# A change to a kernel

A Trainium2 kernel in Tile. Each change is traced through the code before it is run; then its result is given, and at the end why.

## The inputs

From the reference program:

~~~python
D_MODEL = 1024
BATCH = 1
SEQ = 512
DEPTH = 1
DEC_BATCH = 8
DEC_SEQ = 4
PAST_LEN = 1024
PAGE_SIZE = 128
A_HEADS = 8
A_HEAD_DIM = 64
A_WIDTH = A_HEADS * A_HEAD_DIM
B_HEADS = 4
B_KEY_DIM = 128
B_VAL_DIM = 128
B_KEY_WIDTH = B_HEADS * B_KEY_DIM
B_WIDTH = B_HEADS * B_VAL_DIM
MIX_WIDTH = A_WIDTH + B_WIDTH
PROJ_SPLITS = (A_WIDTH, A_WIDTH, A_WIDTH, B_KEY_WIDTH, B_KEY_WIDTH, B_WIDTH, B_WIDTH)
IN_WIDTH = 3 * A_WIDTH + 2 * B_KEY_WIDTH + 2 * B_WIDTH
MOBA_BLOCK = 256
MOBA_TOPK = 3
Q_CHUNK = 64
HG_CHUNK = 16
N_BUCKETS = 32
REL_MAX_DIST = 4096
D_FF = 2816
NORM_EPS = 1e-6
NEG_INF = -1e30
kernel_name = 'hymba_moba_hgrn2_macaron_step'
_drawn_inputs = setup_inputs
def setup_inputs(seed: int = 0) -> dict:
    key = jax.random.key(seed)
    ks = jax.random.split(key, 24)
    n_pages = PAST_LEN // PAGE_SIZE
    n_used = DEC_BATCH * n_pages
    n_phys = n_used + n_used // 4
    def nrm(k, shape, scale):
        return scale * jax.random.normal(k, shape, jnp.float32)
    def gain(k, shape):
        return 1.0 + 0.02 * jax.random.normal(k, shape, jnp.float32)
    page_table = jax.random.permutation(ks[5], n_phys)[:n_used].reshape(DEC_BATCH, n_pages).astype(jnp.int32)
    return {
        'x_prompt': nrm(ks[0], (BATCH, SEQ, D_MODEL), 1.0),
        'x_sample': nrm(ks[1], (DEC_BATCH, DEC_SEQ, D_MODEL), 1.0),
        'cache_k': nrm(ks[2], (DEPTH, n_phys, PAGE_SIZE, A_HEADS, A_HEAD_DIM), 1.0),
        'cache_v': nrm(ks[3], (DEPTH, n_phys, PAGE_SIZE, A_HEADS, A_HEAD_DIM), 1.0),
        'state_hgrn': nrm(ks[4], (DEPTH, DEC_BATCH, B_HEADS, B_KEY_DIM, B_VAL_DIM), 0.5),
        'page_table': page_table,
        'rel_bias_table': nrm(ks[6], (N_BUCKETS, A_HEADS), 0.5),
        'lb_logits': nrm(ks[7], (DEPTH + 1, B_KEY_WIDTH), 1.0),
        'ffn1_norm': gain(ks[8], (DEPTH, D_MODEL)),
        'ffn1_gate': nrm(ks[9], (DEPTH, D_MODEL, D_FF), D_MODEL ** -0.5),
        'ffn1_up': nrm(ks[10], (DEPTH, D_MODEL, D_FF), D_MODEL ** -0.5),
        'ffn1_down': nrm(ks[11], (DEPTH, D_FF, D_MODEL), D_FF ** -0.5),
        'mix_norm': gain(ks[12], (DEPTH, D_MODEL)),
        'w_in': nrm(ks[13], (DEPTH, D_MODEL, IN_WIDTH), D_MODEL ** -0.5),
        'q_norm': gain(ks[14], (DEPTH, A_HEAD_DIM)),
        'k_norm': gain(ks[15], (DEPTH, A_HEAD_DIM)),
        'hgrn_out_norm': gain(ks[16], (DEPTH, B_WIDTH)),
        'w_out': nrm(ks[17], (DEPTH, MIX_WIDTH, D_MODEL), MIX_WIDTH ** -0.5),
        'ffn2_norm': gain(ks[18], (DEPTH, D_MODEL)),
        'ffn2_gate': nrm(ks[19], (DEPTH, D_MODEL, D_FF), D_MODEL ** -0.5),
        'ffn2_up': nrm(ks[20], (DEPTH, D_MODEL, D_FF), D_MODEL ** -0.5),
        'ffn2_down': nrm(ks[21], (DEPTH, D_FF, D_MODEL), D_FF ** -0.5),
    }
def setup_inputs(seed=0):
    import zlib
    import numpy as np
    out = dict(_drawn_inputs(seed))
    spreads = {}
    factors = {'ffn1_norm': 6.325,
     'q_norm': 200.0,
     'k_norm': 26.833,
     'hgrn_out_norm': 159.987,
     'ffn2_norm': 26.22,
     'rel_bias_table': 57.36,
     'cache_k': 3.148,
     'cache_v': 3.152}
    for name, (base, spread) in spreads.items():
        noise = np.random.default_rng([zlib.crc32(name.encode()), seed]).standard_normal(out[name].shape)
        drawn = base * np.exp(spread * noise) if base else spread * noise
        out[name] = __import__('jax').numpy.asarray(drawn.astype(out[name].dtype))
    for name, factor in factors.items():
        out[name] = (out[name] * factor).astype(out[name].dtype)
    return out
~~~

## The kernel

This version passes the check below. Parts that the changes do not touch are left out, as marked.

~~~python
from contextlib import ExitStack
import numpy as np
import concourse.bacc as bacc
import concourse.bass as bass
import concourse.tile as tile
from concourse import mybir
from concourse.bass_utils import run_bass_kernel_spmd
F32 = mybir.dt.float32
F32R = mybir.dt.float32r
I32 = mybir.dt.int32
U8 = mybir.dt.uint8
AF = mybir.ActivationFunctionType
ALU = mybir.AluOpType
AX = mybir.AxisListType
PSUM = bass.MemoryType.PSUM
DRAM = bass.MemoryType.DRAM
D = 1024
KD = D // 128
SEQ = 512
DB = 8
DS = 4
NS = DB * DS
T = SEQ + NS
HT = T // 2
FF = 2816
NFF = FF // 128
FGROUPS = ((0, 8), (8, 8), (16, 6))
AW = 512
HEADS = 8
HD = 64
BH = 4
PAST = 1024
PAGE = 128
NPHYS = 80
EPS = 1e-6
NEG = -1e30
SCALE = HD ** -0.5
COLS = {"qa": 0, "ka": 512, "va": 1024, "qb": 1536, "fb": 2048, "ib": 2560, "gb": 3072}
BUCKET_STARTS = (16, 23, 32, 46, 64, 91, 128, 182, 256, 363, 512, 725, 1024)
RLEN = 1155
RTOP = 1027
RWIN = 639
MAGIC = 1597463007.0
NZ = 4
OVER = 0.0027
MANUAL = True
PRIO = {"head": 4, "prompt": 1, "rest": 2, "score": 0}
IN_ORDER = [(n, int(j)) for n, j in (x.split(":") for x in (
# ... lines 49 to 78 left out
class Engine:
    BASE = {"dve": 0.07, "act": 0.1, "pool": 0.15}
    ELEM = {"dve": 1.04e-3, "act": 0.83e-3, "pool": 2.0e-3}
    def __init__(self, order, part, real):
        self.order, self.part, self.real = order, part, real
    @staticmethod
    def tensors(args, kw):
        for x in list(args) + list(kw.values()):
            t = getattr(x, "tensor", x)
            if hasattr(t, "name") and hasattr(x, "shape"):
                yield t.name
    @staticmethod
    def free(ap):
        n = 1
        for d in ap.shape[1:]:
            n *= d
        return n
    def __getattr__(self, op):
        real = getattr(self.real, op)
        def call(*args, **kw):
            r = real(*args, **kw)
            names = list(self.tensors(args, kw))
            if op == "dma_start":
                self.order.dma(self.part, 4 * args[1].shape[0] * self.free(args[1]), names)
            elif op == "indirect_dma_start":
                self.order.dma(self.part, 4 * args[0].shape[0] * self.free(args[0]),
                               names + [args[3].ap.tensor.name], 1.0)
            else:
                self.order.spend(self.part, self.cost(op, args, kw), names, op)
            return r
# ... lines 109 to 124 left out
class Order:
    def __init__(self):
        self.free = dict.fromkeys(("pe", "dve", "act", "pool", "sp", "dma"), 0.0)
        self.written, self.touched, self.slots = {}, {}, {}
        self.t = 0.0
        self.count = 0
        self.chains = []
    def arrival(self, tile):
        self.t = max(self.t, self.written.get(tile.tensor.name, 0.0))
    def born(self, pool, tag, bufs, name):
        q = self.slots.setdefault((id(pool), tag), [])
        if len(q) == bufs:
            old = q.pop(0)
            self.written[name] = self.touched[name] = self.touched.get(old, 0.0)
        q.append(name)
    def start(self, part, names):
        s = self.free[part]
        for i, n in enumerate(names):
            t = self.touched.get(n, 0.0) if i == 0 else self.written.get(n, 0.0)
            s = max(s, t + 0.1)
        return s
# ... lines 146 to 163 left out
    def dma(self, part, size, names, cost=0.06):
        s = self.start(part, names)
        self.free[part] = s + cost
        e = max(self.free["dma"], s + cost + 1.5) + size / 330e3
        self.free["dma"] = e
        for n in names:
            self.touched[n] = max(e, self.touched.get(n, 0.0))
        self.written[names[0]] = e + 0.3
    def spawn(self, gen, prio=0):
        self.count += 1
        c = {"gen": gen, "ready": self.t, "prio": prio, "wait": None, "n": self.count}
        self.chains.append(c)
    def step(self, c):
        self.t = c["ready"]
        try:
            c["wait"] = next(c["gen"])
        except StopIteration:
            self.chains.remove(c)
        c["ready"] = self.t
    def run(self, backbone):
        wait, done = None, False
        def able(c):
            return c["wait"] is None or c["wait"]()
        while not done or self.chains:
            now = self.free["pe"]
            ready = [c for c in self.chains if able(c)]
            due = [c for c in ready if c["ready"] <= now]
            if due:
                self.step(min(due, key=lambda c: (c["prio"], c["n"])))
            elif not done and (wait is None or wait()):
                self.t = 0.0
                try:
                    wait = next(backbone)
                except StopIteration:
                    done = True
            else:
                assert ready, "every chain waits for another"
                c = min(ready, key=lambda c: c["ready"])
                self.free["pe"] = max(now, c["ready"])
                self.step(c)
class Core:
    def __init__(self, nc, order):
        self.tensor = Engine(order, "pe", nc.tensor)
        self.vector = Engine(order, "dve", nc.vector)
        self.scalar = Engine(order, "act", nc.scalar)
        self.gpsimd = Engine(order, "pool", nc.gpsimd)
        self.sync = Engine(order, "sp", nc.sync)
        self.allow_non_contiguous_dma = nc.allow_non_contiguous_dma
class Build:
    def __init__(self, tc, a, o, ctx):
        self.tc, self.a, self.o, self.ctx = tc, a, o, ctx
        self.order = Order()
        self.nc = Core(tc.nc, self.order)
        self.n = 0
    def tl(self, pool, shape, tag, dt=F32, bufs=1):
        self.n += 1
        t = pool.tile(list(shape), dt, name=f"{tag}_{self.n}", tag=tag, bufs=bufs)
        self.order.born(pool, tag, bufs, t.name)
        return t
    def mm2(self):
        return self.tl(self.ps, [128, 2, 512], "mm", bufs=2)
    def sm(self):
        return self.tl(self.ps, [128, 512], "sm", bufs=4)
    @staticmethod
    def halves(x):
        return x.rearrange("p (h t) -> p h t", h=2)
    @staticmethod
    def tiles(x):
        return x.rearrange("p (i c) -> p i c", i=4)
    def weight_blocks(self):
        a, out = self.a, []
        def block(m, r0, nk, c0):
            out.append((m[r0:r0 + 128 * nk, c0:c0 + 128], nk))
        def ffn(p):
            for g0, ng in FGROUPS:
                for f in range(g0, g0 + ng):
                    block(a[p + "_gate"][0], 0, KD, 128 * f)
                    block(a[p + "_up"][0], 0, KD, 128 * f)
                for m in range(KD):
                    block(a[p + "_down"][0], 128 * g0, ng, 128 * m)
        ffn("ffn1")
        for n, j in IN_ORDER:
            block(a["w_in"][0], 0, KD, COLS[n] + 128 * j)
        for m in range(KD):
            block(a["w_out"][0], 0, KD, 128 * m)
        ffn("ffn2")
        return out
    def w_dma(self):
        if self.w_loaded < len(self.blocks):
            src, nk = self.blocks[self.w_loaded]
            raw = self.tl(self.wp, [128, 8, 128], "raw", bufs=2)
            self.nc.sync.dma_start(raw[:, :nk], src.rearrange("(k p) m -> p k m", p=128))
            self.w_raw.append((raw, nk))
            self.w_loaded += 1
    def w_split(self):
        if self.w_raw:
            nc = self.nc
            raw, nk = self.w_raw.pop(0)
            hi = self.tl(self.wp, [128, 8, 128], "whi", F32R, bufs=2)
            lo = self.tl(self.wp, [128, 8, 128], "wlo", F32R, bufs=2)
            nc.scalar.copy(hi[:, :nk], raw[:, :nk])
            nc.vector.tensor_tensor(lo[:, :nk], raw[:, :nk], hi[:, :nk].bitcast(F32), op=ALU.subtract)
            self.w_ready.append((hi, lo))
    def weights_start(self):
        self.blocks = self.weight_blocks()
        self.w_loaded, self.w_raw, self.w_ready = 0, [], []
        self.w_dma()
        self.w_dma()
    def next_w(self, ahead=True):
        if not self.w_ready:
            self.w_split()
            self.w_dma()
        w = self.w_ready.pop(0)
        if ahead:
            self.w_split()
            self.w_dma()
        return w
    def gemm_unit(self, ps, w, k, x, first, last):
        nc = self.nc
        (hi, lo), (xh, xl) = w, x
        for i, (ww, xx) in enumerate(((hi, xh), (hi, xl), (lo, xh))):
            for h in range(2):
                nc.tensor.matmul(ps[:, h, :HT], ww[:, k], xx[:, h * HT:(h + 1) * HT],
                                 start=first and i == 0, stop=last and i == 2)
    def gemm(self, ps, x, nk, order=None):
        w = self.next_w()
        ks = order or range(nk)
        for n, k in enumerate(ks):
            self.gemm_unit(ps, w, k, x[k], n == 0, n == nk - 1)
            yield
    def split_x(self, src, k, scale, pool=None):
        nc = self.nc
        hi = self.tl(pool or self.xp, [128, T], f"xh{k}", F32R)
        lo = self.tl(pool or self.xp, [128, T], f"xl{k}", F32R)
        if scale is None:
            nc.scalar.copy(hi, src)
            nc.vector.tensor_tensor(lo, src, hi.bitcast(F32), op=ALU.subtract)
        else:
            nc.scalar.activation(hi, src, AF.Identity, scale=scale)
            nc.vector.scalar_tensor_tensor(lo, src, scale, hi.bitcast(F32), op0=ALU.mult, op1=ALU.subtract)
        return hi, lo
    def rsqrt(self, src, scale, n, tag):
        nc = self.nc
        v = self.tl(self.sp, [128, n], "v_" + tag)
        nc.vector.tensor_scalar(v, src, scale, EPS, op0=ALU.mult, op1=ALU.add)
        yi = self.tl(self.sp, [128, n], "y_" + tag, I32, bufs=2)
        t = self.tl(self.sp, [128, n], "t_" + tag)
        nc.vector.tensor_scalar(yi, v.bitcast(I32), 1, None, op0=ALU.logical_shift_right)
        nc.vector.tensor_scalar(yi, yi, -1.0, MAGIC, op0=ALU.mult, op1=ALU.add)
        y = yi.bitcast(F32)
        for _ in range(3):
            nc.vector.tensor_tensor(t, y, y, op=ALU.mult)
            nc.vector.scalar_tensor_tensor(t, t, -0.5, v, op0=ALU.mult, op1=ALU.mult)
            nc.vector.scalar_tensor_tensor(y, t, 1.5, y, op0=ALU.add, op1=ALU.mult)
        return y
    TOK0 = (0, 128, 256, 384, T - 128)
    def norm_add(self, m, x):
        nc = self.nc
        if m == 0:
            self.sq = self.tl(self.sp, [128, T], "sqsum")
            nc.scalar.activation(self.sq, x, AF.Square)
        else:
            s = self.tl(self.sp, [128, T], "sq1", bufs=2)
            nc.scalar.activation(s, x, AF.Square)
            nc.gpsimd.tensor_tensor(self.sq, self.sq, s, op=ALU.add)
    def norm(self):
        nc = self.nc
        self.R = None
        yield
        pa, pb = self.sm(), self.sm()
        for i, t0 in enumerate(self.TOK0):
            p = pa[:, 128 * i:128 * i + 128] if i < 4 else pb[:, :128]
            nc.tensor.matmul(p, self.sq[:, t0:t0 + 128], self.ones, start=True, stop=True)
        v = self.tl(self.sp, [128, 5], "nv")
        nc.vector.tensor_copy(v[:, :4], self.tiles(pa)[:, :, 0])
        nc.vector.tensor_copy(v[:, 4:], pb[:, :1])
        r = self.rsqrt(v, 1.0 / D, 5, "n")
        yield
        pa, pb = self.sm(), self.sm()
        for i in range(5):
            p = pa[:, 128 * i:128 * i + 128] if i < 4 else pb[:, :128]
            nc.tensor.matmul(p, r[:, i:i + 1].to_broadcast([128, 128]), self.ident, start=True, stop=True)
        R = self.tl(self.sp, [128, T], "R")
        nc.vector.tensor_copy(R[:, :SEQ], pa)
        nc.scalar.copy(R[:, SEQ:], pb[:, 96:128])
        self.R = R
    def have_R(self):
        return self.R is not None
    def ffn(self, pool, x, xg, done, first=None):
        nc = self.nc
        for g0, ng in FGROUPS:
            hs = []
            for f in range(g0, g0 + ng):
                if f == 0 and first:
                    pg = self.tl(pool, [128, T], "t_g", bufs=2)
                    pu = self.tl(pool, [128, T], "t_u")
                    for d, p in ((pg, first[0]), (pu, first[1])):
                        nc.scalar.copy(self.halves(d), p[:, :, :HT])
                    pg, pu = self.halves(pg), self.halves(pu)
                else:
                    pg = self.mm2()
                    yield from self.gemm(pg, xg, KD)
                yield self.have_R
                t = self.tl(pool, [128, T], "t_g", bufs=2)
                nc.vector.tensor_tensor(self.halves(t), pg[:, :, :HT], self.halves(self.R), op=ALU.mult)
                s = self.tl(pool, [128, T], "t_s", bufs=2)
                nc.scalar.activation(s, t, AF.Silu)
                nc.vector.tensor_tensor(s, s, self.R, op=ALU.mult)
                if f or not first:
                    pu = self.mm2()
                    yield from self.gemm(pu, xg, KD)
                h = self.tl(pool, [128, T], "t_h", bufs=2)
                nc.vector.tensor_tensor(self.halves(h), pu[:, :, :HT], self.halves(s), op=ALU.mult)
                hi = self.tl(pool, [128, T], f"hh{f - g0}", F32R)
                lo = self.tl(pool, [128, T], f"hl{f - g0}", F32R)
                nc.scalar.copy(hi, h)
                nc.vector.tensor_tensor(lo, h, hi.bitcast(F32), op=ALU.subtract)
                hs.append((hi, lo))
            for m in range(KD):
                pd = self.mm2()
                yield from self.gemm(pd, hs, ng)
                nc.vector.scalar_tensor_tensor(self.halves(x[m]), pd[:, :, :HT], 0.5, self.halves(x[m]),
                                               op0=ALU.mult, op1=ALU.add)
                if g0 + ng == NFF:
                    done(m)
    def setup(self):
        nc, a, ctx, tc = self.nc, self.a, self.ctx, self.tc
        self.cp = ctx.enter_context(tc.tile_pool(name="const", bufs=1))
        self.sp = ctx.enter_context(tc.tile_pool(name="small", bufs=1))
        self.wp = ctx.enter_context(tc.tile_pool(name="weights", bufs=1))
        self.xp = ctx.enter_context(tc.tile_pool(name="xg", bufs=1))
        self.ps = ctx.enter_context(tc.tile_pool(name="psum", bufs=1, space=PSUM))
        self.dp = ctx.enter_context(tc.tile_pool(name="scratch", bufs=1, space=DRAM))
        fc = self.cp.tile([128, 142], F32, name="fc")
        nc.sync.dma_start(fc, a["fconst"])
        self.ident = fc[:, :128]
        self.bones = fc[:, 128:130]
        self.iota4 = fc[:, 130:134]
        self.bmask = fc[:32, 134:142]
        self.ones = self.cp.tile([128, 128], F32, name="ones")
        nc.vector.memset(self.ones, 1.0)
        self.gains = self.cp.tile([128, 3, KD], F32, name="gains")
    def small(self, rp):
        nc, a = self.nc, self.a
        loads = []
        def load(dst, src):
            loads.append((dst, src))
        self.lm = self.cp.tile([128, 7, 64], U8, name="lm")
        self.lmi = rp.tile([128, 7, 64], I32, name="lmi")
        load(self.lmi, a["lmask"].rearrange("p (l c) -> p l c", l=7))
        self.qkg = self.cp.tile([128, 2], F32, name="qkg")
        for i, n in enumerate(("k_norm", "q_norm")):
            for h in range(2):
                load(self.qkg[64 * h:64 * h + 64, i:i + 1], a[n].rearrange("l d -> d l"))
        self.gkrow = self.cp.tile([128, 2, HD], F32, name="gkrow")
# ... lines 419 to 421 left out
        self.hgain = self.cp.tile([128, BH], F32, name="hgain")
        load(self.hgain, a["hgrn_out_norm"].rearrange("l (h v) -> v (l h)", h=BH))
        self.lbl = self.cp.tile([128, 2, BH], F32, name="lbl")
        for i in range(2):
            load(self.lbl[:, i], a["lb_logits"][i].rearrange("(h k) -> k h", h=BH))
        self.pt = self.cp.tile([128, DB], I32, name="pt")
# ... lines 428 to 431 left out
        self.ic = self.cp.tile([128, 5], I32, name="ic")
        load(self.ic, a["iconst"])
        self.tab = rp.tile([33, HEADS], F32, name="tab")
        nc.gpsimd.memset(self.tab[32:33], NEG)
        load(self.tab[:32], a["rel_bias_table"])
        self.oh = rp.tile([33, RLEN], F32, name="oh")
        load(self.oh, a["onehot"])
        self.rs = rp.tile([HEADS, RLEN], F32, name="rsb")
        for dst, src in loads:
# ... lines 441 to 447 left out
    def small_setup(self):
# ... lines 449 to 451 left out
        mx = self.cp.tile([128, BH], F32, name="lbmax")
        nc.vector.tensor_tensor(mx, lbl[:, 0], lbl[:, 1], op=ALU.max)
        for i in range(2):
            nc.vector.tensor_tensor(lbl[:, i], lbl[:, i], mx, op=ALU.subtract)
        nc.scalar.activation(lbl, lbl, AF.Exp)
        nc.vector.tensor_tensor(mx, lbl[:, 0], lbl[:, 1], op=ALU.add)
        nc.vector.reciprocal(mx, mx)
        fs = self.cp.tile([128, 3, BH], F32, name="fscale")
        nc.vector.scalar_tensor_tensor(fs[:, 0], lbl[:, 1], 0.5, mx, op0=ALU.mult, op1=ALU.mult)
        nc.vector.tensor_scalar(fs[:, 1], fs[:, 0], -1.0, 1.0, op0=ALU.mult, op1=ALU.add)
        nc.vector.tensor_scalar(fs[:, 2], fs[:, 0], -1.0, None, op0=ALU.mult)
        self.fs = fs
        self.idx = self.cp.tile([128, DB, 4], I32, name="idx")
        for q in range(4):
            nc.vector.scalar_tensor_tensor(self.idx[:, :, q], self.pt, 64.0,
                                           self.ic[:, q:q + 1].to_broadcast([128, DB]), op0=ALU.mult, op1=ALU.add)
        for c0 in range(0, RLEN, 512):
            n = min(512, RLEN - c0)
            p = self.sm()
            nc.tensor.matmul(p[:HEADS, :n], self.tab, self.oh[:, c0:c0 + n], start=True, stop=True)
            nc.vector.tensor_copy(self.rs[:, c0:c0 + n], p[:HEADS, :n])
        rd = self.dp.tile([HEADS, RLEN], F32, name="rbias")
        nc.sync.dma_start(rd, self.rs)
        self.rp = self.dp.tile([HEADS, 128, RWIN], F32, name="rprompt")
        nc.sync.dma_start(self.rp, bass.AP(tensor=rd.tensor, offset=rd.offset + RLEN - RWIN,
                                           ap=[[RLEN, HEADS], [0, 128], [1, RWIN]]))
        self.rq = self.dp.tile([HEADS, DS, RLEN], F32, name="rsample")
        nc.sync.dma_start(self.rq, bass.AP(tensor=rd.tensor, offset=rd.offset,
                                           ap=[[RLEN, HEADS], [0, DS], [1, RLEN]]))
    def load_x(self, p, x):
        nc, a = self.nc, self.a
        gr = p.tile([3 * KD, 128], F32, name="grow")
        for i, n in enumerate(("ffn1_norm", "mix_norm", "ffn2_norm")):
            nc.scalar.dma_start(gr[KD * i:KD * i + KD], a[n].rearrange("l (k p) -> (l k) p", p=128))
        s = p.tile([NS, D], F32, name="xins")
        nc.scalar.dma_start(s, a["x_sample"].rearrange("b t d -> (b t) d"))
        xin = p.tile([128, 4, D], F32, name="xin")
        src = a["x_prompt"][0].rearrange("(i p) d -> p i d", p=128)
        for c in range(0, D, 256):
            nc.sync.dma_start(xin[:, :, c:c + 256], src[:, :, c:c + 256])
            if c == 0:
                self.weights_start()
        g = self.sm()
        nc.tensor.transpose(g[:, :3 * KD], gr, self.ident[:3 * KD, :3 * KD])
        nc.vector.tensor_copy(self.gains.rearrange("p a k -> p (a k)"), g[:, :3 * KD])
        pss = self.sm()
        for k in range(KD):
            nc.tensor.transpose(pss[:, NS * k:NS * k + NS], s[:, 128 * k:128 * k + 128], self.ident[:NS, :NS])
        for k in range(KD):
            nc.scalar.copy(x[k][:, SEQ:], pss[:, NS * k:NS * k + NS])
        xg = []
        self.w_split()
        self.w_split()
        first = [(self.mm2(), self.w_ready.pop(0)) for _ in range(2)]
        def product(k):
            for ps, w in first:
                self.gemm_unit(ps, w, k, xg[k], k == 0, k == KD - 1)
        for k in range(KD):
            ps = self.sm()
            for i in range(4):
                nc.tensor.transpose(ps[:, 128 * i:128 * i + 128], xin[:, i, 128 * k:128 * k + 128], self.ident)
            if k % 2:
                nc.vector.tensor_copy(x[k][:, :SEQ], ps)
            else:
                nc.scalar.copy(x[k][:, :SEQ], ps)
            xg.append(self.split_x(x[k], k, self.gains[:, 0, k:k + 1]))
            self.norm_add(k, x[k])
            if k:
                product(k - 1)
        product(KD - 1)
        self.w_dma()
        self.w_dma()
        return xg, [ps for ps, _ in first]
    def ffn1(self, xspill):
        nc = self.nc
        with self.tc.tile_pool(name="ffn1", bufs=1) as pool, self.tc.tile_pool(name="relb", bufs=1) as rp:
            x = [pool.tile([128, T], F32, name=f"x{k}") for k in range(KD)]
            with self.tc.tile_pool(name="xin", bufs=1) as p:
                xg, first = self.load_x(p, x)
            self.order.spawn(self.norm())
            self.R = None
            self.order.spawn(self.small(rp))
            out = []
            def done(m):
                out.append(self.split_x(x[m], m, self.gains[:, 1, m:m + 1]))
                self.norm_add(m, x[m])
                nc.sync.dma_start(xspill[m], x[m])
            yield from self.ffn(pool, x, xg, done, first)
        self.R = None
        self.order.spawn(self.norm())
        self.xg = out
    def project(self, pool, tag, scale=None, bufs=1):
        nc = self.nc
        ps = self.mm2()
        yield from self.gemm(ps, self.xg, KD)
        yield self.have_R
        z = self.tl(pool, [128, T], tag, bufs=bufs)
        if scale is None:
            nc.vector.tensor_tensor(self.halves(z), ps[:, :, :HT], self.halves(self.R), op=ALU.mult)
        else:
            nc.vector.scalar_tensor_tensor(self.halves(z), ps[:, :, :HT], scale, self.halves(self.R),
                                           op0=ALU.mult, op1=ALU.mult)
        return z
    def to_tokens(self, z, dst, dst_s, eng=None):
        nc = self.nc
        ps, p2 = self.sm(), self.sm()
        for i in range(4):
            nc.tensor.transpose(ps[:, 128 * i:128 * i + 128], z[:, 128 * i:128 * i + 128], self.ident)
        nc.tensor.transpose(p2[:NS, :128], z[:, SEQ:], self.ident)
        nc.scalar.copy(dst, self.tiles(ps))
        nc.vector.tensor_copy(dst_s, p2[:NS, :128])
    def pair_qk(self, j, zk, zq):
        nc, mp = self.nc, self.mp
# ... lines 565 to 615 left out
    def pair_v(self, j, z):
        nc, mp = self.nc, self.mp
        yield
        vt = self.tl(mp, [128, 4, 128], "vt", bufs=2)
        self.to_tokens(z, vt, self.vs[:, 128 * j:128 * j + 128])
        nc.sync.dma_start(self.o["v_prompt"][0, 0].rearrange("(i p) h d -> p i (h d)", p=128)
                          [:, :, 128 * j:128 * j + 128], vt)
        self.vts[j] = vt
        self.nv += 1
        self.z_free += 1
        if self.nv == 4:
            nc.sync.dma_start(self.o["v_sample"][0].rearrange("b t h d -> (b t) (h d)"), self.vs)
    def bias_load(self, j):
        for hh in range(2):
            B = self.tl(self.mp, [128, 512], f"bias{hh}", bufs=self.NBIAS)
            self.nc.sync.dma_start(B, bass.AP(tensor=self.rp.tensor,
                                              offset=self.rp.offset + (2 * j + hh) * 128 * RWIN + 127,
                                              ap=[[RWIN - 1, 128], [1, 512]]))
            self.bias[2 * j + hh] = B
    def prompt_tile(self, j, i):
        nc, mp = self.nc, self.mp
# ... lines 637 to 641 left out
        for hh in range(2):
# ... lines 643 to 655 left out
        for hh in range(2):
# ... lines 657 to 674 left out
    def prompt_pair(self, j):
        yield lambda: self.nqk > j and self.nv > j and self.done_prompt >= j
        for i in range(4):
            self.order.spawn(self.prompt_tile(j, i), PRIO["prompt"])
        yield lambda: self.ntile[j] == 4
        if j + self.NBIAS < 4:
            self.bias_load(j + self.NBIAS)
        self.done_prompt += 1
    def sample_setup(self):
        nc, mp = self.nc, self.mp
        self.KS = mp.tile([128, 4, NS], F32, name="KS")
        self.QB = mp.tile([128, DB * 32 + 24], F32, name="QB")
        nc.gpsimd.memset(self.QB, 0.0)
        self.vs = mp.tile([NS, 512], F32, name="vs")
        self.AS = mp.tile([128, 4, NS], F32, name="AS")
        sb = mp.tile([128, PAST + DS], F32, name="sbias")
# ... lines 691 to 700 left out
        self.sbias = sb
    def gather(self, src, b, q, tag, bufs):
        t = self.tl(self.mp, [128, 1024], tag, bufs=bufs)
        rows = src[0].rearrange("n (r s) h d -> (n r) (s h d)", s=2)
        self.nc.gpsimd.indirect_dma_start(t, None, rows,
                                          bass.IndirectOffsetOnAxis(ap=self.idx[:, b, q:q + 1], axis=0))
        return t.rearrange("p (s c) -> p s c", s=2)
    def load_k(self, b, q):
        self.kq[b, q] = self.gather(self.a["cache_k"], b, q, "K", self.NK)
    def load_v(self, b, q):
        self.vq[b, q] = self.gather(self.a["cache_v"], b, q, "V", self.NV)
    @staticmethod
    def ahead(b, q, n):
        x = 4 * b + q + n
        return (x // 4, x % 4) if x < 4 * DB else None
    def sample_scores(self, b):
        nc, mp = self.nc, self.mp
        SC = self.tl(mp, [128, PAST + NS], "SC", bufs=2)
        G = self.tl(mp, [128, 5, 4], "G", bufs=2)
        for q in range(4):
            K = self.kq.pop((b, q))
            self.order.arrival(K)
            yield
            KT = self.tl(mp, [128, 4, 2, 128], "KT", bufs=self.NKT)
# ... lines 725 to 737 left out
            S = self.sm()[:, :256]
# ... lines 739 to 752 left out
    def sample_rest(self, b):
        nc, mp = self.nc, self.mp
        SC, G = self.scored.pop(b)
# ... lines 756 to 764 left out
        blocks = SC[:, :PAST].rearrange("p (i n q) -> p n i q", i=8, n=4)
# ... lines 766 to 774 left out
        PT = self.tl(mp, [128, 8 * 32 + 24], "PT")
        nc.gpsimd.memset(PT[:, 256:], 0.0)
        PO = self.tl(mp, [NS, 32 + 24], "PO")
# ... lines 778 to 785 left out
        ps = self.sm()
# ... lines 787 to 795 left out
        for q in range(4):
# ... lines 797 to 799 left out
            V = self.vq.pop((b, q))
# ... lines 801 to 816 left out
        for hh in range(2):
# ... lines 818 to 821 left out
    def first_gathers(self):
        yield lambda: self.nqk >= 3
        for i in range(self.NK):
            self.load_k(i // 4, i % 4)
        yield lambda: self.nqk == 4
        for i in range(self.NV):
            self.load_v(i // 4, i % 4)
    def samples_scores(self):
        yield lambda: self.nqk == 4
        for b in range(DB):
            if b >= 2:
                yield lambda b=b: self.soft_done >= b - 1
            yield from self.sample_scores(b)
            yield
    def samples_rest(self):
        for b in range(DB):
            yield lambda b=b: b in self.scored and self.nv == 4
            yield from self.sample_rest(b)
            yield
    def hgrn_head(self, h, zf, zq, zi):
        nc, mp, a = self.nc, self.mp, self.a
# ... lines 843 to 853 left out
        V = self.tl(mp, [128, 4, 128], "hV")
# ... lines 855 to 860 left out
        def lr(x, n, w):
            v = x[:, :n].rearrange("p (m two w) -> p m two w", two=2, w=w)
            return v[:, :, 0], v[:, :, 1]
        def prepare(lv):
            w = 1 << lv
            n = T if lv < 2 else SEQ
            if lv == 0:
                KH = k
            else:
                KH = self.tl(mp, [128, T], "hkh", bufs=2)
# ... lines 871 to 874 left out
            QH = self.tl(mp, [128, T // 2], "hqh", bufs=2)
# ... lines 876 to 883 left out
        at = self.tl(mp, [128, 4, 128], "at")
# ... lines 885 to 892 left out
        ps, p2 = self.sm(), self.sm()
# ... lines 894 to 901 left out
        for lv in range(9):
            w = 1 << lv
            KH, QH = hold
# ... lines 905 to 959 left out
        sq = self.tl(self.sp, [128, T], "sq1", bufs=2)
# ... lines 961 to 974 left out
        ps = self.sm()
# ... lines 976 to 980 left out
        for g in range(2):
# ... lines 982 to 987 left out
            if g == 0:
# ... lines 989 to 996 left out
                if h in self.rec_set:
                    nc.vector.scalar_tensor_tensor(rec[:, :SEQ], p1, gn, rec[:, :SEQ], op0=ALU.mult, op1=ALU.mult)
                    nc.vector.scalar_tensor_tensor(rs, x, gn, rs, op0=ALU.mult, op1=ALU.mult)
                else:
                    nc.scalar.activation(rec[:, :SEQ], p1, AF.Identity, scale=gn)
                    nc.vector.tensor_scalar(rs, x, gn, None, op0=ALU.mult)
                self.rec_set.add(h)
                self.recd.add(h)
            ps = self.sm()
            nc.tensor.matmul(ps, kts, vm.rearrange("p b v -> p (b v)"), start=True, stop=True)
            nc.vector.tensor_tensor(s, s, ps.rearrange("p (b v) -> p b v", b=4), op=ALU.add)
            nc.sync.dma_start(self.o["state_sample"][0, 4 * g:4 * g + 4, h].rearrange("b k v -> k b v"), s)
        self.heads_done = h + 1
    def gate(self, j, z):
        nc = self.nc
        first = j not in self.rec_set
        t = self.rec[j] if first else self.tl(self.sp, [128, T], "sq1", bufs=2)
        nc.scalar.activation(t, z, AF.Tanh)
        nc.vector.scalar_tensor_tensor(t, t, 1.0, z, op0=ALU.add, op1=ALU.mult)
        if not first:
            nc.vector.tensor_tensor(self.rec[j], self.rec[j], t, op=ALU.mult)
        self.rec_set.add(j)
        self.gated.add(j)
    def heads(self):
        for h in range(BH):
            yield lambda h=h: h in self.zs
            yield from self.hgrn_head(h, *self.zs.pop(h))
            yield
    def split_mixed(self, parts):
        nc = self.nc
        for ready, k in parts:
            yield ready
            if k < 4:
                nc.vector.tensor_copy(self.attn[k][:, SEQ:], self.AS[:, k])
            self.mixed[k] = self.split_x(self.attn[k] if k < 4 else self.rec[k - 4], k, None)
    NBIAS, NK, NV, NKT = 1, 3, 3, 1
    def mix(self):
        nc = self.nc
        with self.tc.tile_pool(name="mix", bufs=1) as mp:
            self.mp = mp
            self.attn = [mp.tile([128, T], F32, name=f"attn{j}") for j in range(4)]
            self.rec = [mp.tile([128, T], F32, name=f"rec{j}") for j in range(4)]
            self.pair, self.vts, self.bias, self.kq, self.vq = {}, {}, {}, {}, {}
            self.scored, self.zs = {}, {}
            self.ntile = [0] * 4
# ... lines 1042 to 1056 left out
            for n, j in IN_ORDER:
                if n == "gb":
                    yield lambda: self.z_used - self.z_free < NZ
                    z = yield from self.project(mp, "z", 0.5, bufs=NZ)
                    self.z_used += 1
                    self.z_free += 1
                    self.gate(j, z)
                    continue
                if n in ("ka", "va"):
                    yield lambda j=j: j < 2 or self.done_prompt >= j - 1
                if n != "gb":
                    yield lambda: self.z_used - self.z_free < NZ
                z = yield from self.project(mp, "z", 0.5 if n in ("fb", "qb") else None, bufs=NZ)
                self.z_used += 1
                zp[n, j] = z
# ... lines 1072 to 1075 left out
                elif n == "ib":
                    self.zs[j] = (zp["fb", j], zp["qb", j], z)
            self.mixed = {}
            parts = [(lambda h=h: h in self.gated and h in self.recd, 4 + h) for h in range(3)]
            parts += [(lambda: self.rest_done == DB and self.done_prompt == 4, j) for j in range(4)]
            parts += [(lambda: 3 in self.gated and 3 in self.recd, 7)]
            self.order.spawn(self.split_mixed(parts), 1)
            self.wo = [(m, self.mm2(), self.next_w(m == 0)) for m in range(2)]
            LAG = 3
            for n in range(KD + LAG):
                for m, ps, w in self.wo:
                    i = n - LAG * m
                    if 0 <= i < KD:
                        k = parts[i][1]
                        yield lambda i=i: len(self.mixed) > i
                        self.gemm_unit(ps, w, k, self.mixed[k], i == 0, i == KD - 1)
                        yield
                if n == KD - 1:
                    self.w_split()
                    self.w_dma()
            yield lambda: self.heads_done == BH
            self.mix_order = [k for _, k in parts]
    def ffn2(self, xspill):
        nc = self.nc
        with self.tc.tile_pool(name="ffn2", bufs=1) as pool:
            x = [pool.tile([128, T], F32, name=f"y{k}") for k in range(KD)]
            for k in range(KD):
                nc.sync.dma_start(x[k], xspill[k])
            xg = []
            for m in range(KD):
                if m < 2:
                    ps = self.wo[m][1]
                else:
                    ps = self.mm2()
                    yield from self.gemm(ps, self.mixed, KD, self.mix_order)
                nc.vector.tensor_tensor(self.halves(x[m]), ps[:, :, :HT], self.halves(x[m]), op=ALU.add)
                xg.append(self.split_x(x[m], m, self.gains[:, 2, m:m + 1], pool))
                self.norm_add(m, x[m])
            self.R = None
            self.order.spawn(self.norm())
            out = self.o["y_prompt"][0].rearrange("(i p) d -> p i d", p=128)
            out_s = self.o["y_sample"].rearrange("b t d -> (b t) d")
            def store(m):
                yield
                y = self.tl(pool, [128, 4, 128], "yt", bufs=2)
                ys = self.tl(pool, [NS, 128], "ys", bufs=2)
                self.to_tokens(x[m], y, ys)
                nc.sync.dma_start(out[:, :, 128 * m:128 * m + 128], y)
                nc.sync.dma_start(out_s[:, 128 * m:128 * m + 128], ys)
                self.stored += 1
            self.stored = 0
            yield from self.ffn(pool, x, xg, lambda m: self.order.spawn(store(m)))
            yield lambda: self.stored == KD
    def run(self):
        self.setup()
        xspill = [self.dp.tile([128, T], F32, name=f"xs{k}") for k in range(KD)]
        def backbone():
            yield from self.ffn1(xspill)
            yield from self.mix()
            yield from self.ffn2(xspill)
        if MANUAL:
            with self.tc.manual_schedule():
                self.order.run(backbone())
        else:
            self.order.run(backbone())
OUTPUTS = {
    "y_prompt": (1, SEQ, D), "y_sample": (DB, DS, D),
    "k_prompt": (1, 1, SEQ, HEADS, HD), "v_prompt": (1, 1, SEQ, HEADS, HD),
    "state_prompt": (1, 1, BH, 128, 128),
# ... lines 1145 to 1147 left out
def kernel(**inputs):
# ... lines 1149 to 1152 left out
    a = {n: nc.dram_tensor(n, list(v.shape), mybir.dt.from_np(v.dtype), kind="ExternalInput").ap()
         for n, v in arrays.items()}
    o = {n: nc.dram_tensor(n, list(s), F32, kind="ExternalOutput").ap() for n, s in OUTPUTS.items()}
# ... lines 1156 to 1161 left out
~~~

## The check

Each version is built for the chip and then run in the instruction-level simulator with its race detector on. The run must end, and the outputs must be finite and agree with the reference within bounds. A version can fail by a data race, a semaphore race, a deadlock, NaN or inf, wrong values, a read of memory that it has not written, or a refusal by the build. The simulator fills memory that was never written with NaN and refuses most reads of bytes that still belong to an earlier tile. Tile gives a tile its slot at its first write; tiles of one tag take their slots in the order in which the code first writes them, while other ready work may be reordered; a deadlock over slots is found when the kernel is built.

## Change 1, to the kernel above

~~~diff
--- before.py
+++ after.py
@@ -1,4 +1,4 @@
-from contextlib import ExitStack
+from contextlib import ExitStack, contextmanager
 import numpy as np
 import concourse.bacc as bacc
 import concourse.bass as bass
@@ -214,16 +214,28 @@
         self.tc, self.a, self.o, self.ctx = tc, a, o, ctx
         self.order = Order()
         self.nc = Core(tc.nc, self.order)
-        self.n = 0
+        self.n = self.nmm = self.nsm = 0
+        self.px_kind = None
     def tl(self, pool, shape, tag, dt=F32, bufs=1):
         self.n += 1
         t = pool.tile(list(shape), dt, name=f"{tag}_{self.n}", tag=tag, bufs=bufs)
         self.order.born(pool, tag, bufs, t.name)
         return t
     def mm2(self):
-        return self.tl(self.ps, [128, 2, 512], "mm", bufs=2)
+        self.nmm += 1
+        pool = self.px if self.px_kind == "mm" and self.nmm % 2 else self.ps
+        return self.tl(pool, [128, 2, 512], "mm")
     def sm(self):
+        self.nsm += 1
+        if self.px_kind == "sm" and self.nsm % 3 == 0:
+            return self.tl(self.px, [128, 512], "sm", bufs=2)
         return self.tl(self.ps, [128, 512], "sm", bufs=4)
+    @contextmanager
+    def psum_rest(self, kind):
+        with self.tc.tile_pool(name="psum_" + kind, bufs=1, space=PSUM) as self.px:
+            self.px_kind = kind
+            yield
+            self.px_kind = None
     @staticmethod
     def halves(x):
         return x.rearrange("p (h t) -> p h t", h=2)
@@ -264,18 +276,29 @@
             nc.scalar.copy(hi[:, :nk], raw[:, :nk])
             nc.vector.tensor_tensor(lo[:, :nk], raw[:, :nk], hi[:, :nk].bitcast(F32), op=ALU.subtract)
             self.w_ready.append((hi, lo))
-    def weights_start(self):
-        self.blocks = self.weight_blocks()
-        self.w_loaded, self.w_raw, self.w_ready = 0, [], []
-        self.w_dma()
-        self.w_dma()
-    def next_w(self, ahead=True):
+    def first_weights(self):
+        nc = self.nc
+        src, nk = self.blocks[self.w_loaded]
+        self.w_loaded += 1
+        raw = self.tl(self.wp, [128, 8, 128], "raw", bufs=2)
+        hi = self.tl(self.wp, [128, 8, 128], "whi", F32R, bufs=2)
+        lo = self.tl(self.wp, [128, 8, 128], "wlo", F32R, bufs=2)
+        parts = [slice(i, i + nk // 2) for i in (0, nk // 2)]
+        def load(i):
+            nc.sync.dma_start(raw[:, parts[i]], src.rearrange("(k p) m -> p k m", p=128)[:, parts[i]])
+        def split(i):
+            k = parts[i]
+            nc.scalar.copy(hi[:, k], raw[:, k])
+            nc.vector.tensor_tensor(lo[:, k], raw[:, k], hi[:, k].bitcast(F32), op=ALU.subtract)
+        return (hi, lo), load, split
+    def next_w(self):
         if not self.w_ready:
             self.w_split()
             self.w_dma()
         w = self.w_ready.pop(0)
-        if ahead:
+        if not self.w_ready:
             self.w_split()
+        if len(self.w_raw) < 2:
             self.w_dma()
         return w
     def gemm_unit(self, ps, w, k, x, first, last):
@@ -325,7 +348,7 @@
         else:
             s = self.tl(self.sp, [128, T], "sq1", bufs=2)
             nc.scalar.activation(s, x, AF.Square)
-            nc.gpsimd.tensor_tensor(self.sq, self.sq, s, op=ALU.add)
+            (nc.vector if m == KD - 1 else nc.gpsimd).tensor_tensor(self.sq, self.sq, s, op=ALU.add)
     def norm(self):
         nc = self.nc
         self.R = None
@@ -349,36 +372,49 @@
         self.R = R
     def have_R(self):
         return self.R is not None
+    def hidden(self, pool, i, pg):
+        nc = self.nc
+        t = self.tl(pool, [128, T], "t_g", bufs=2)
+        nc.vector.tensor_tensor(self.halves(t), pg[:, :, :HT], self.halves(self.R), op=ALU.mult)
+        s = self.tl(pool, [128, T], "t_s", bufs=2)
+        nc.scalar.activation(s, t, AF.Silu)
+        nc.vector.tensor_tensor(s, s, self.R, op=ALU.mult)
+        def then(pu):
+            h = self.tl(pool, [128, T], "t_h", bufs=2)
+            nc.vector.tensor_tensor(self.halves(h), pu[:, :, :HT], self.halves(s), op=ALU.mult)
+            hi = self.tl(pool, [128, T], f"hh{i}", F32R)
+            lo = self.tl(pool, [128, T], f"hl{i}", F32R)
+            nc.scalar.copy(hi, h)
+            nc.vector.tensor_tensor(lo, h, hi.bitcast(F32), op=ALU.subtract)
+            return hi, lo
+        return then
     def ffn(self, pool, x, xg, done, first=None):
         nc = self.nc
         for g0, ng in FGROUPS:
             hs = []
+            late = []
             for f in range(g0, g0 + ng):
                 if f == 0 and first:
-                    pg = self.tl(pool, [128, T], "t_g", bufs=2)
-                    pu = self.tl(pool, [128, T], "t_u")
-                    for d, p in ((pg, first[0]), (pu, first[1])):
+                    for tag, p in zip(("t_s", "t_h"), first):
+                        d = self.tl(pool, [128, T], tag, bufs=2)
                         nc.scalar.copy(self.halves(d), p[:, :, :HT])
-                    pg, pu = self.halves(pg), self.halves(pu)
-                else:
-                    pg = self.mm2()
-                    yield from self.gemm(pg, xg, KD)
-                yield self.have_R
-                t = self.tl(pool, [128, T], "t_g", bufs=2)
-                nc.vector.tensor_tensor(self.halves(t), pg[:, :, :HT], self.halves(self.R), op=ALU.mult)
-                s = self.tl(pool, [128, T], "t_s", bufs=2)
-                nc.scalar.activation(s, t, AF.Silu)
-                nc.vector.tensor_tensor(s, s, self.R, op=ALU.mult)
-                if f or not first:
+                        late.append(self.halves(d))
+                    continue
+                pg = self.mm2()
+                yield from self.gemm(pg, xg, KD)
+                if late or self.R is None:
                     pu = self.mm2()
                     yield from self.gemm(pu, xg, KD)
-                h = self.tl(pool, [128, T], "t_h", bufs=2)
-                nc.vector.tensor_tensor(self.halves(h), pu[:, :, :HT], self.halves(s), op=ALU.mult)
-                hi = self.tl(pool, [128, T], f"hh{f - g0}", F32R)
-                lo = self.tl(pool, [128, T], f"hl{f - g0}", F32R)
-                nc.scalar.copy(hi, h)
-                nc.vector.tensor_tensor(lo, h, hi.bitcast(F32), op=ALU.subtract)
-                hs.append((hi, lo))
+                    yield self.have_R
+                    if late:
+                        hs.append(self.hidden(pool, 0, late[0])(late[1]))
+                        late = []
+                    hs.append(self.hidden(pool, f - g0, pg)(pu))
+                    continue
+                then = self.hidden(pool, f - g0, pg)
+                pu = self.mm2()
+                yield from self.gemm(pu, xg, KD)
+                hs.append(then(pu))
             for m in range(KD):
                 pd = self.mm2()
                 yield from self.gemm(pd, hs, ng)
@@ -487,44 +523,77 @@
         nc.scalar.dma_start(s, a["x_sample"].rearrange("b t d -> (b t) d"))
         xin = p.tile([128, 4, D], F32, name="xin")
         src = a["x_prompt"][0].rearrange("(i p) d -> p i d", p=128)
-        for c in range(0, D, 256):
-            nc.sync.dma_start(xin[:, :, c:c + 256], src[:, :, c:c + 256])
-            if c == 0:
-                self.weights_start()
+        def load(c, n):
+            nc.sync.dma_start(xin[:, :, c:c + n], src[:, :, c:c + n])
+        self.blocks = self.weight_blocks()
+        self.w_loaded, self.w_raw, self.w_ready = 0, [], []
+        w = [self.first_weights() for _ in range(2)]
+        load(0, 128)
+        w[0][1](0)
+        load(128, 128)
+        w[0][1](1)
+        w[1][1](0)
+        load(256, 256)
+        w[1][1](1)
+        load(512, 256)
+        load(768, 256)
         g = self.sm()
         nc.tensor.transpose(g[:, :3 * KD], gr, self.ident[:3 * KD, :3 * KD])
         nc.vector.tensor_copy(self.gains.rearrange("p a k -> p (a k)"), g[:, :3 * KD])
+        turned, xg = {}, []
+        def turn(k):
+            if k < KD:
+                turned[k] = ps = self.sm()
+                for i in range(4):
+                    nc.tensor.transpose(ps[:, 128 * i:128 * i + 128], xin[:, i, 128 * k:128 * k + 128], self.ident)
+        def take(k):
+            if k % 2:
+                nc.vector.tensor_copy(x[k][:, :SEQ], turned[k])
+            else:
+                nc.scalar.copy(x[k][:, :SEQ], turned[k])
+            xg.append(self.split_x(x[k], k, self.gains[:, 0, k:k + 1]))
+        turn(0)
         pss = self.sm()
         for k in range(KD):
             nc.tensor.transpose(pss[:, NS * k:NS * k + NS], s[:, 128 * k:128 * k + 128], self.ident[:NS, :NS])
+        xs = p.tile([128, KD, NS], F32, name="xs")
+        nc.vector.tensor_copy(xs, pss[:, :KD * NS].rearrange("p (k t) -> p k t", k=KD))
         for k in range(KD):
-            nc.scalar.copy(x[k][:, SEQ:], pss[:, NS * k:NS * k + NS])
-        xg = []
+            nc.gpsimd.tensor_copy(x[k][:, SEQ:], xs[:, k])
+        turn(1)
+        w[0][2](0)
+        take(0)
+        ps = [self.mm2(), self.mm2()]
+        LAG = 3
+        for n in range(KD + LAG):
+            turn(n + 2)
+            if n == 1:
+                w[0][2](1)
+            if n + 1 < KD:
+                take(n + 1)
+            if n == 1:
+                w[1][2](0)
+            if n == 2:
+                w[1][2](1)
+            if n < KD:
+                self.norm_add(n, x[n])
+            for m in range(2):
+                k = n - LAG * m
+                if 0 <= k < KD:
+                    self.gemm_unit(ps[m], w[m][0], k, xg[k], k == 0, k == KD - 1)
+                if n == 4 and m == 0:
+                    self.w_dma()
+                    self.w_dma()
+                if n == KD - 1 and m == 0:
+                    self.w_split()
         self.w_split()
-        self.w_split()
-        first = [(self.mm2(), self.w_ready.pop(0)) for _ in range(2)]
-        def product(k):
-            for ps, w in first:
-                self.gemm_unit(ps, w, k, xg[k], k == 0, k == KD - 1)
-        for k in range(KD):
-            ps = self.sm()
-            for i in range(4):
-                nc.tensor.transpose(ps[:, 128 * i:128 * i + 128], xin[:, i, 128 * k:128 * k + 128], self.ident)
-            if k % 2:
-                nc.vector.tensor_copy(x[k][:, :SEQ], ps)
-            else:
-                nc.scalar.copy(x[k][:, :SEQ], ps)
-            xg.append(self.split_x(x[k], k, self.gains[:, 0, k:k + 1]))
-            self.norm_add(k, x[k])
-            if k:
-                product(k - 1)
-        product(KD - 1)
         self.w_dma()
         self.w_dma()
-        return xg, [ps for ps, _ in first]
+        return xg, ps
     def ffn1(self, xspill):
         nc = self.nc
-        with self.tc.tile_pool(name="ffn1", bufs=1) as pool, self.tc.tile_pool(name="relb", bufs=1) as rp:
+        with self.tc.tile_pool(name="ffn1", bufs=1) as pool, self.tc.tile_pool(name="relb", bufs=1) as rp, \
+                self.psum_rest("mm"):
             x = [pool.tile([128, T], F32, name=f"x{k}") for k in range(KD)]
             with self.tc.tile_pool(name="xin", bufs=1) as p:
                 xg, first = self.load_x(p, x)
@@ -1032,7 +1101,7 @@
     NBIAS, NK, NV, NKT = 1, 3, 3, 1
     def mix(self):
         nc = self.nc
-        with self.tc.tile_pool(name="mix", bufs=1) as mp:
+        with self.tc.tile_pool(name="mix", bufs=1) as mp, self.psum_rest("sm"):
             self.mp = mp
             self.attn = [mp.tile([128, T], F32, name=f"attn{j}") for j in range(4)]
             self.rec = [mp.tile([128, T], F32, name=f"rec{j}") for j in range(4)]
@@ -1080,31 +1149,24 @@
             parts += [(lambda: self.rest_done == DB and self.done_prompt == 4, j) for j in range(4)]
             parts += [(lambda: 3 in self.gated and 3 in self.recd, 7)]
             self.order.spawn(self.split_mixed(parts), 1)
-            self.wo = [(m, self.mm2(), self.next_w(m == 0)) for m in range(2)]
-            LAG = 3
-            for n in range(KD + LAG):
-                for m, ps, w in self.wo:
-                    i = n - LAG * m
-                    if 0 <= i < KD:
-                        k = parts[i][1]
-                        yield lambda i=i: len(self.mixed) > i
-                        self.gemm_unit(ps, w, k, self.mixed[k], i == 0, i == KD - 1)
-                        yield
-                if n == KD - 1:
-                    self.w_split()
-                    self.w_dma()
+            self.wo = self.mm2()
+            w = self.next_w()
+            for i, (_, k) in enumerate(parts):
+                yield lambda i=i: len(self.mixed) > i
+                self.gemm_unit(self.wo, w, k, self.mixed[k], i == 0, i == KD - 1)
+                yield
             yield lambda: self.heads_done == BH
             self.mix_order = [k for _, k in parts]
     def ffn2(self, xspill):
         nc = self.nc
-        with self.tc.tile_pool(name="ffn2", bufs=1) as pool:
+        with self.tc.tile_pool(name="ffn2", bufs=1) as pool, self.psum_rest("mm"):
             x = [pool.tile([128, T], F32, name=f"y{k}") for k in range(KD)]
             for k in range(KD):
-                nc.sync.dma_start(x[k], xspill[k])
+                nc.gpsimd.dma_start(x[k], xspill[k])
             xg = []
             for m in range(KD):
-                if m < 2:
-                    ps = self.wo[m][1]
+                if m == 0:
+                    ps = self.wo
                 else:
                     ps = self.mm2()
                     yield from self.gemm(ps, self.mixed, KD, self.mix_order)
~~~

### Trace

1. The diff, in order.
   - `mm2`: tag "mm" drops to one slot in `ps`; odd `nmm` goes to pool `px` while `px_kind` is "mm".
   - `sm`: every third tile goes to `px` (2 slots) while the kind is "sm".
   - `psum_rest`: opens and closes `px`.
   - `first_weights`: two half loads and splits of raw/whi/wlo. `next_w`: conditional refill.
   - `norm_add`: the last add moves to vector.
   - `hidden`/`ffn`: the first tile's products are parked in t_s and t_h, t_u is gone, and f=1 is computed before R.
   - `load_x`: transposes run ahead, new tile `xs`, gpsimd copies, LAG of 3.
   - `mix`: one `wo` tile. `ffn2`: x is loaded on the gpsimd queue, and only m=0 is prepared.

2. PSUM space. "mm" [128,2,512] fp32 takes 4096 bytes, two banks. `ps` holds 2 + 4 = 6 banks. `px` holds either one mm tile (2 banks) or two sm tiles (2 banks). The total is 8, exactly the eight banks of 2 KiB that the Trainium skill's PSUM page gives.

3. Pool nesting. In `ffn1` the order is ffn1, relb, px, then xin opened and closed inside. In `mix` it is mp, then px. Both close last-in first-out. Could a chain still use a `px` tile after closing? In `mix` the body ends after `len(self.mixed) > 7`, which needs `rest_done == DB`, `done_prompt == 4` and head 3 in `recd`, and then `heads_done == BH`, set after the last `self.sm()` use in `hgrn_head`. In `ffn1` and `ffn2`, `px` serves only mm tiles, and those belong to the backbone in all printed code. That closes it.

4. sm rotation in `mix`. Index n with n%3==0 goes to `px`, reused at n+6. For n%3==1 the following `ps` tiles are n+1, n+3, n+4, n+6, so the fourth is at n+6. For n%3==2 they are n+2, n+3, n+5, n+6, again n+6. Counted as a strict rotation, every slot is now reused after six allocations where four was the earlier distance. Across the kind change only some tiles leave `ps`, so the distance counted this way never drops below four. Hidden holders of sm tiles get more room, not less.

5. mm rotation. In `load_x`, nmm 1 is `px` and 2 is `ps`. At f=0 both are copied by `nc.scalar.copy(self.halves(d), p[:, :, :HT])`. At f=1, pg is nmm 3 (`px`) and pu is 4 (`ps`), both held until `have_R`. Can both land in one pool and block on its single slot? Consecutive calls alternate parity, so no. The same holds in `ffn2` whichever parity `mix` leaves. `norm`, which R waits for, takes only sm tiles.

6. mm in `mix`: one slot. `project` emits its gemm, then the multiply that reads it, before the next `mm2()`. `self.wo` takes the slot after the last project. Does a chain want an mm tile meanwhile? Hidden lines of the chains are not visible. Before the change, though, `self.wo` held both slots while heads, prompt tiles and sample rests were still awaited, and those had to finish. `ffn2` reads `self.wo` at m=0, before any other `mm2()`; the `ps` pool outlives `mix`.

7. `load_x`, sm slots (4, kind "mm"). g=1, turned[0]=2, pss=3, turned[1]=4. At n=0, turned[2] takes g's slot, read by the gains copy. Counted as a strict rotation, at n=1 turned[3] takes turned[0]'s, read in `take(0)`. In the same count, at n=2 turned[4] takes pss's, read by the `xs` copy. At n=3, turned[5] takes turned[1]'s, read in `take(1)` at n=0. At n=5, turned[7] takes turned[3]'s, read at n=2. No reader comes after the reuse.

8. `load_x` data. `xs` is [128,8,32], written whole by vector from pss columns 0–255; gpsimd then copies SBUF to SBUF, legal since it touches no PSUM. `take(0)` follows, so x[0] is complete: columns 0–511 from turned[0], 512–543 from xs. `take(n+1)` precedes `norm_add(n+1)`. The xin columns are covered by 128+128+256+256+256 = 1024.

9. `load_x` weights. nk=8, so the parts are 0:4 and 4:8. Is any k multiplied before its split? For m=0, k=0 at n=0 follows `w[0][2](0)`; k=4 at n=4 follows the split at n=1. For m=1, k=0 at n=3 follows n=1; k=4 at n=7 follows n=2. At n=4 two `w_dma()` reuse both raw slots, whose last reads were emitted at n=1 and n=2. At n=7 `w_split()` comes after the m=0 unit with k=7, the last reader of the first hi/lo. The second `w_split()` comes after n=10, where m=1 has k=7. Two more loads then reuse raws already split. Blocks 0 and 1 went to the pair, so order is kept.

10. `next_w`. Start: ready 2, raw 2. First call: ready 1, no split, no load. Second call: ready 0, split into the slot of the tile whose gemm is already emitted, raw 1, load, raw 2. From there each call leaves one tile in use and one ready. Middle trip in `mix`: `wo` calls it after the last project's gemm, and w_out block 0 is used there; `ffn2` m=1..7 takes the seven others. At the end `w_dma` does nothing, and the two loaded plus one ready tiles drain in order. Counts match.

11. `ffn` with `late`. late[0] is t_s #1, late[1] is t_h #1, each viewed [128,2,272]. Then `hidden(pool, 0, late[0])(late[1])` takes t_g #1, t_s #2, t_h #2. `hidden(pool, 1, pg)(pu)` takes t_g #2, t_s #3 in late[0]'s slot, already read by the multiply, and t_h #3 in late[1]'s slot, already read. hs gets index 0, then 1, and hh0/hh1 match. In `ffn2`, f=0 uses the pair path if R is None, or the plain path if the norm finished during pg's gemm; `yield self.have_R` covers a change after the test.

12. `norm_add` with m=7: vector adds into `self.sq` after gpsimd's adds for 1–6. Both are SBUF, same shapes, start partition 0, and the cross-engine dependency is on a tracked tile. The arithmetic stays elementwise fp32.

13. `nc.gpsimd.dma_start(x[k], xspill[k])`. Same dtype, 128 rows of 2176 bytes, so no special DMA feature is involved. The Trainium skill's DMA page warns that queue placement orders nothing and that a reader must wait for the writer's completion. The xspill tensors are DRAM pool tiles, so the read-after-write gets a semaphore; the destination is pool memory released by `mix`, also tracked.

14. SBUF space. Ffn1 loses t_u (2176 bytes) and xin gains `xs` (1024 bytes). On balance there is no growth.

15. Chain waits. The removed w_split/w_dma inside the wo loop is replaced by the refill in `next_w`. The new loop waits only on `len(self.mixed) > i`, which `split_mixed` satisfies in the order of `parts` without needing an mm slot. No circular wait appears.

16. Weighing. No printed line leads to a fault. The riskiest new access is the single mm slot held by `self.wo` while chains still run; it is closed by the alternation and by `ps = self.wo` being consumed before the next `mm2()`. The residual doubt lies in hidden lines that might take an mm tile early in `mix`. The forecast is that it passes.

Verdict before the run: it passes the check (chance of passing: 87 in 100).

### Result

The version passed the check.

## Why change 1 passed

A near version deadlocked:

~~~text
DeadlockException: Deadlock detected!
Tile whi_467_4384 (needed by I-4386, InstTensorCopy from kernel.py::99) is waiting for a slot of tag 'whi' of pool 'weights' (bufs=2); all of that tag's slots are held by whi_450_4241, whi_457_4293.
Tile raw_469_4388 (needed by I-4389, InstDMACopy from kernel.py::99) is waiting for a slot of tag 'raw' of pool 'weights' (bufs=2); all of that tag's slots are held by raw_452_4245, raw_459_4297.
If the tiles on a line above must be live at the same time, raise bufs= for their tag or give some of them another tag.
  line 1217, in kernel: with tile.TileContext(nc) as tc, ExitStack() as ctx:
~~~

From that version to this one:

~~~diff
--- before.py
+++ after.py
@@ -292,11 +292,12 @@
             nc.vector.tensor_tensor(lo[:, k], raw[:, k], hi[:, k].bitcast(F32), op=ALU.subtract)
         return (hi, lo), load, split
-    def next_w(self, ahead=True):
+    def next_w(self):
         if not self.w_ready:
             self.w_split()
             self.w_dma()
         w = self.w_ready.pop(0)
-        if ahead:
+        if not self.w_ready:
             self.w_split()
+        if len(self.w_raw) < 2:
             self.w_dma()
         return w
~~~

The easiest place to break is the weight look-ahead. `load_x` leaves two ready hi/lo pairs and two raw tiles, and "whi", "wlo" and "raw" each have `bufs=2`. In `next_w`, the popped pair's matmuls are emitted only after the call returns. `if not self.w_ready:` skips the split while another pair is ready, so a new `whi` takes the slot of a pair whose gemm is already emitted. `if len(self.w_raw) < 2:` does the same for raw.

The near version, under `if ahead:`, always ran `w_split()` and `w_dma()`. The call popped `whi_450_4241`, `whi_457_4293` stayed ready, and `whi_467_4384` became a third live tile. `raw_469_4388` needed the slot of `raw_452_4245`, whose reader is that blocked split. These are the holders the message names.

A third tile alone need not deadlock, since the popped pair's matmuls could free it. A cycle needs one of those matmuls to sit behind work queued after the blocked copy, subtract or load. Many earlier calls got through, and the name counter is consistent with a point just after `ffn1`'s last down blocks. The link there is likely a chain such as `norm` (PE, vector, PE), but the message does not name it. The rule comes from the code and the message.

On a chip. No chip run of this version is shown, and a pass in the simulator leaves that open.

The trace in hindsight. The forecast was right. Step 10 decided it: from two ready and two raw, the first call neither splits nor loads, and the second splits "into the slot of the tile whose gemm is already emitted". Recounted, that holds. One reason in step 16 is false: while `self.wo` is held in `mix`, `px_kind` is "sm", so every `mm2()` goes to `ps` and no alternation protects its slot; what closes it is step 6, that nothing else takes an mm tile before `ps = self.wo` is read. Step 16 named the single mm slot held by `self.wo` as the riskiest access, while the near version fell at the look-ahead that step 10 had closed. Steps 3, 6 and 15 rested partly on left-out chain lines, and the pass settles their doubt about a chain taking an mm tile in `mix`, or using `px` after it closes, for the build and the simulator.

To carry over. When a change alters how many tiles a prefetch queue holds at entry, count the popped tile still to be read, those ready and the one about to be written against `bufs`, and check whether the pending readers can end up queued behind work that waits on the blocked write.
